# A change to a kernel

A Trainium2 kernel in raw Bass. Each change is traced through the code before it is run; then its result is given, and at the end why.

## The inputs

From the reference program:

~~~python
D_MODEL = 2048
BATCH = 1
SEQ = 256
DEPTH = 1
MIX_WIDTH = D_MODEL
RWKV_HEAD_DIM = 64
RWKV_WIDTH = MIX_WIDTH // 2
RWKV_HEADS = RWKV_WIDTH // RWKV_HEAD_DIM
DECAY_LORA = 64
AAA_LORA = 64
GATE_LORA = 160
DIFF_HEAD_DIM = 64
DIFF_V_DIM = 2 * DIFF_HEAD_DIM
DIFF_WIDTH = MIX_WIDTH // 2
DIFF_HEADS = DIFF_WIDTH // DIFF_V_DIM
DIFF_QK_WIDTH = 2 * DIFF_HEADS * DIFF_HEAD_DIM
Q_BLOCK = 128
ROPE_THETA = 10000.0
D_FF = ((8 * D_MODEL // 3 + 255) // 256) * 256
N_BRANCHES = 2
NORM_EPS = 1e-6
RWKV_GN_EPS = 64e-5
SUBLN_EPS = 1e-5
RWKV_SEG_SIZES = (RWKV_WIDTH, RWKV_WIDTH, RWKV_WIDTH, DECAY_LORA, DECAY_LORA, AAA_LORA, AAA_LORA, GATE_LORA)
RWKV_COLS = sum(RWKV_SEG_SIZES)
DIFF_COLS = 2 * DIFF_QK_WIDTH + DIFF_WIDTH
GATE_COLS = N_BRANCHES * D_MODEL
IN_COLS = RWKV_COLS + DIFF_COLS + GATE_COLS
kernel_name = 'hybrid_rwkv7_diffattn_macaron_encoder'
~~~

The reference program's inputs, by name, type and shape:

~~~text
x: float32 [1, 256, 2048]
ffn1_pre_g: float32 [1, 2048]
ffn1_w_gu: float32 [1, 2048, 11264]
ffn1_w_down: float32 [1, 5632, 2048]
ffn1_post_g: float32 [1, 2048]
mix_pre_g: float32 [1, 2048]
w_in: float32 [1, 2048, 10656]
mu_prev: float32 [1, 3488]
mu_next: float32 [1, 3488]
w0: float32 [1, 2, 1024]
w_up: float32 [1, 2, 64, 1024]
a0: float32 [1, 2, 1024]
a_up: float32 [1, 2, 64, 1024]
g_up: float32 [1, 160, 1024]
k_k: float32 [1, 1024]
k_a: float32 [1, 1024]
r_k: float32 [1, 16, 64]
gn_w: float32 [1, 1024]
gn_b: float32 [1, 1024]
lambda_q1: float32 [1, 64]
lambda_k1: float32 [1, 64]
lambda_q2: float32 [1, 64]
lambda_k2: float32 [1, 64]
subln_g: float32 [1, 128]
w_branch_a: float32 [1, 1024, 2048]
w_branch_b: float32 [1, 1024, 2048]
w_out: float32 [1, 2048, 2048]
mix_post_g: float32 [1, 2048]
ffn2_pre_g: float32 [1, 2048]
ffn2_w_gu: float32 [1, 2048, 11264]
ffn2_w_down: float32 [1, 5632, 2048]
ffn2_post_g: float32 [1, 2048]
~~~

## The kernel

This version passes the check below. Parts that the changes do not touch are left out, as marked.

~~~python
import math
from contextlib import ExitStack
import numpy as np
import concourse.bass as bass
from concourse import mybir
F32 = mybir.dt.float32
F32R = mybir.dt.float32r
ALU = mybir.AluOpType
ACT = mybir.ActivationFunctionType
AX = mybir.AxisListType
P = 128
D = 2048
T = 256
NT = T // P
KB = D // P
FF = ((8 * D // 3 + 255) // 256) * 256
CW = 512
# ... lines 18 to 21 left out
NPAIR = 8
# ... lines 23 to 26 left out
RCOLS = 3 * RW + 4 * LORA + GLORA
DCOLS = 3 * 1024
NBLK = -(-RCOLS // P)
C = 64
NC_ = T // C
NM = 2 * NPAIR
# ... lines 33 to 37 left out
QSLOTS = 1 + NM * 3 * NC_ + 2 * NC_
# ... lines 39 to 44 left out
R_F1, R_MIX, R_F2, R_MUP, R_MUN, R_W0 = 0, 16, 32, 48, 76, 104
# ... lines 46 to 66 left out
def layer(nc, a, out):
# ... lines 68 to 83 left out
    class Pass:
# ... lines 85 to 94 left out
        def uses(self, i, u):
            return (self.q0 + i * self.unroll + u) // 2 if isinstance(i, int) else \
                i * (self.unroll // 2) + (self.q0 + u) // 2
        def pair(self, u):
            return (self.q0 + u) % 2
# ... lines 100 to 107 left out
        ps = []
# ... lines 109 to 114 left out
    p_rw = Pass(6, 8, 2, CW, lambda i, u, j: rows_cols(wi, 0, j, (2 * i + u) * CW, CW))
    p_rw7 = Pass(1, 8, 1, RCOLS - 6 * CW, lambda i, u, j: rows_cols(wi, 0, j, 6 * CW, RCOLS - 6 * CW))
    p_dif = Pass(6, 8, 2, CW, lambda i, u, j: rows_cols(wi, 0, j, RCOLS + (2 * i + u) * CW, CW))
    p_gate = Pass(8, 8, 2, CW, lambda i, u, j: rows_cols(wi, 0, j, RCOLS + DCOLS + (2 * i + u) * CW, CW))
    p_br = Pass(8, 4, 2, CW, lambda i, u, j: rows_cols((w_branch_a[0], w_branch_b[0])[u], 0, j, i * CW, CW))
    p_out = Pass(4, 8, 2, CW, lambda i, u, j: rows_cols(w_out[0], 0, j, (2 * i + u) * CW, CW))
    ffn2 = make_ffn(ffn[1])
    passes = [p for g in ffn1 for p in g] + [p_rw, p_rw7, p_dif, p_gate, p_br, p_out] + [p for g in ffn2 for p in g]
# ... lines 123 to 126 left out
    gate_dram = scratch("gate_dram", (T, 2 * D))
# ... lines 128 to 130 left out
    n_dram = scratch("n_dram", (2, NM, NC_, C, C))
    z_dram = scratch("z_dram", (2, NM, NC_, C, C))
    ctx = ExitStack()
    with ctx:
# ... lines 135 to 138 left out
        ps = ctx.enter_context(nc.psum_tensor("ps", [P, 8, 512], F32))
# ... lines 140 to 149 left out
        headsum = kc[:, K_HEAD:K_MN]
        def room(*names):
            scope = ExitStack()
            tiles = [sb(scope, *n) for n in names]
            return scope, tiles
        def ffn_room(tag):
            return room(("h" + tag, [P, NT, D]), ("f" + tag, [P, NT, D]),
                        ("hthi" + tag, [P, 24, T], F32R), ("htlo" + tag, [P, 24, T], F32R),
                        ("sg" + tag, [P, NT, CW]), ("hm" + tag, [P, NT, CW]), ("gain" + tag, [P, D]))
        s1, F1 = ffn_room("1")
        vrows = F1[1]
        s1.close()
        s_proj, (proj, ybuf, vst, lgd, gupa, gupb, sqb, s16, gst, selt1) = room(
            ("proj", [P, NT, NBLK * P]), ("ybuf", [P, 2, T + 2]), ("vst", [P, 2, T]),
# ... lines 164 to 166 left out
        s_q, (q, beta, pend) = room(("q", [P, QSLOTS, C]), ("beta", [P, NM, T]), ("pend", [P, NM, NC_]))
        s_rk, (rr, kr, kkn, wup, aup, lwa) = room(
            ("rr", [P, NPAIR, T]), ("kr", [P, NPAIR, T]), ("kkn", [P, NPAIR, T]),
            ("wup", [P, RW]), ("aup", [P, RW]), ("lwa", [P, 2, T]))
        bst, vb1 = (q[:, QSLOTS - 8 + 4 * i:QSLOTS - 4 + 4 * i, :].rearrange("p c t -> p (c t)") for i in range(2))
        s_e, (dst_a, tz, ie, eie, ld, aa, kd, kds, nst) = room(
            ("dst_a", [P, 2, NT, CW]), ("tz", [P, 2, T]), ("ie", [P, 2, T]), ("eie", [P, 3, T]), ("ld", [P, T]), ("aa", [P, T]), ("kd", [P, T]),
            ("kds", [P, T]), ("nst", [P, 2, NC_, C]))
        s_e.close()
        s_rk.close()
        s_z, (z, zt, gst_g) = room(("z", [P, C, C]), ("zt", [P, 32 * 32]), ("gst_g", [P, 2, NT, CW]))
        s_z.close()
        s_r, (zs, vb, vrev, mb, wt, gh, sv, ik, oc) = room(
            ("zs", [P, NM * NC_, C]), ("vb", [P, T]), ("vrev", [P, T]), ("mb", [P, 2, NC_, 4 * C]),
            ("wt", [P, 2, NC_, 2 * C]), ("gh", [P, 2, 2 * NC_, 2 * C]), ("sv", [P, 2, NC_, 2 * C]), ("ik", [P, NC_, 2 * C]), ("oc", [P, NPAIR, T]))
        s_r.close()
        s_q.close()
        s_y, (ythi, ytlo) = room(("ythi", [P, 16, T], F32R), ("ytlo", [P, 16, T], F32R))
        s_qkv, (qk, va, pa, pb) = room(("qk", [P, NT, 2 * RW]), ("va", [P, NT, RW]), ("pa", [P, RW]), ("pb", [P, RW]))
        s_n, (osq, o16, selt2, bo, gg) = room(
            ("osq", [P, 2, T]), ("o16", [NH, 4, T]), ("selt2", [NH, NPAIR * P]), ("bo", [P, NPAIR, T]), ("gg", [P, NPAIR, T]))
        s_n.close()
        s_t, (ra, rb, qt_, kt_, lamv, lamb, mx, su, pex, am, amt, ov, oj, os_) = room(
# ... lines 190 to 195 left out
        s_m, (gbuf, mg, mt) = room(("gbuf", [P, 2, 2, NT, CW]), ("mg", [P, NT, D]), ("mt", [P, NT, CW]))
        s_m.close()
        s_y.close()
        s2, F2 = ffn_room("2")
# ... lines 200 to 204 left out
        pair_free = [sem("pair_free0"), sem("pair_free1")]
# ... lines 206 to 213 left out
        st_out = [sem("st_out0"), sem("st_out1")]
# ... lines 215 to 220 left out
        za_mm, za_act, ex_in, ex_out, aa_ready, ra_ready, q_ready = (
            sem(n) for n in ("za_mm", "za_act", "ex_in", "ex_out", "aa_ready", "ra_ready", "q_ready"))
        bon_in, bon_mm, bon_st, bon_out, v1_in = (sem(n) for n in ("bon_in", "bon_mm", "bon_st", "bon_out", "v1_in"))
        n_mm, n_st, z_in, z_done, z_out, zs_in = (sem(n) for n in ("n_mm", "n_st", "z_in", "z_done", "z_out", "zs_in"))
        n_out = [sem("n_out0"), sem("n_out1")]
# ... lines 226 to 247 left out
        def slot_of(p, u, j):
            return (p.n0 + u * p.slots + j) % RING
        def walk(eng, p, slot, hooks=(), carried=(), skip=0):
            def turn(i, first):
# ... lines 252 to 276 left out
        def filler(steps):
            def fill(k):
                for _ in range(k):
                    next(steps, None)
# ... lines 281 to 293 left out
        def _(sp):
# ... lines 295 to 312 left out
        def _(act):
# ... lines 314 to 318 left out
            def split_hi(p):
                def slot(n, i, u, j):
                    s = slot_of(p, u, j)
                    k = p.n0 + u * p.slots + j
                    act.wait_ge(landed[s], i * (16 * p.unroll * p.slots // RING) + 16 * (k // RING + 1))
# ... lines 324 to 327 left out
            def ahead(p):
                for k in range(RING):
                    split_hi(p)(p.n0 + k, 0, 0, k)
            def sum_squares(nth, e, src, junk):
                for t in range(NT):
                    nc.scalar.activation(junk, src[:, t, :], ACT.Square,
                                         accum_out=sm[:, 6 * e + t:6 * e + t + 1]).then_inc(ss_ready, 1)
                    if t + 1 < NT:
                        act.wait_ge(ss_ready, NT * nth + t + 1)
            def transposed_hi(e, col):
                for k in range(KB):
# ... lines 339 to 342 left out
                    else:
                        nc.scalar.activation(uhi[:, k, :], bank, ACT.Identity,
                                             scale=vec[:, col + k:col + k + 1]).then_inc(ut_hi, 1)
            def chunk_squares(p, nth, F):
                def fn(i, u):
                    c = 2 * i + u
                    act.wait_ge(pair_free[p.pair(u)], p.uses(i, u) + 1)
                    if not (isinstance(c, int) and 4 * nth + c == 0):
                        act.wait_ge(fs_ready, 4 * nth + c)
# ... lines 352 to 356 left out
            def feed_forward(w, F, groups, e, pre_split):
                h, f, hthi, htlo, sg, hm, gain = F
                def group(g, gu, dn, carried):
                    f0, f1 = FF_GROUPS[g]
                    fb = w * FFC + f0
                    def silu(i):
                        if not (isinstance(i, int) and gu.uses(i, 1) == 0):
                            act.wait_ge(pair_free[gu.pair(1)], gu.uses(i, 1))
# ... lines 365 to 368 left out
                        last.then_inc(pair_free[gu.pair(0)], 1)
# ... lines 370 to 385 left out
            act.dma_start(F1[0][:, :, :], x[0].rearrange("(t p) d -> p t d", p=P)).then_inc(x_in, 16)
            ahead(passes[0])
            act.wait_ge(x_in, 16)
            junk1 = F1[2][:, 0:8, :].rearrange("p k t -> p (k t)")
            junk2 = F2[2][:, 0:8, :].rearrange("p k t -> p (k t)")
# ... lines 391 to 394 left out
            sum_squares(0, 0, F1[0], junk1)
            act.wait_ge(rstd_ready, 1)
            feed_forward(0, F1, ffn1, 0, True)
            ahead(p_rw)
            transposed_hi(1, R_MIX)
            sum_squares(1, 2, F1[0], junk1)
            act.wait_ge(rstd_ready, 3)
            def to_proj(p, c0):
                def fn(i, u):
                    act.wait_ge(slots_used, p.end(i, u))
                    for t in range(NT):
                        last = nc.scalar.activation(proj[:, t, bass.ds((p.unroll * i + u) * CW + c0, p.width)],
                                                    ps[:, 2 * p.pair(u) + t, 0:p.width], ACT.Identity, scale=rstd(2, t))
                    last.then_inc(pair_free[p.pair(u)], 1)
                return fn
            def to_stage(p, tile, func, before):
                def fn(i, u):
                    act.wait_ge(slots_used, p.end(i, u))
                    b = p.pair(u)
                    if not (isinstance(i, int) and i + before == 0):
                        act.wait_ge(st_out[b], 16 * i + 16 * before)
                    for t in range(NT):
                        last = nc.scalar.activation(tile[:, b, t, :], ps[:, 2 * b + t, :], func, scale=rstd(2, t))
                    last.then_inc(pair_free[b], 1)
                return fn
            act.wait_ge(h_saved, 16)
            carried = walk(act, p_rw, split_hi(p_rw), each_chunk(p_rw, to_proj(p_rw, 0)), (), skip=RING)
            carried = walk(act, p_rw7, split_hi(p_rw7), each_chunk(p_rw7, to_proj(p_rw7, 6 * CW)), carried)
            for _, fn in carried:
                fn()
            dif_out = to_stage(p_dif, dst_a, ACT.Identity, 0)
            first_gates = [lambda k=k: split_hi(p_gate)(p_gate.n0 + k, 0, 0, k) for k in range(RING)]
            fill = filler(in_steps(p_dif, split_hi(p_dif), each_chunk(p_dif, dif_out),
                                   first_gates[:-1] + [lambda: (first_gates[-1](), dif_out(2, 1))]))
            fill(LEAD + BEFORE_SHIFT)
            for n in range(NBLK):
# ... lines 431 to 435 left out
                fill(IN_SHIFT[n % 2])
# ... lines 437 to 441 left out
            for b in range(NPAIR):
# ... lines 443 to 448 left out
                fill(IN_KK[b % 2])
            act.wait_ge(kk_max, 1)
            nc.scalar.activation(s16[:, 1, :], s16[:, 0, :], ACT.Sqrt).then_inc(kk_sqrt, 1)
            for b in range(NPAIR):
# ... lines 453 to 455 left out
                nc.scalar.activation(gst[:, b % 2, :], ps[:, 4 + b % 2, 0:T], ACT.Copy).then_inc(g_st, 1)
                fill(IN_G[b % 2])
# ... lines 458 to 463 stand in the diff
                if m:
                    act.wait_ge(aa_ready, m)
                for w, col in ((0, D_W0), (1, D_A0)):
                    last = nc.scalar.activation(tz[:, w, :], ps[:, 4 + m % 2, w * T:(w + 1) * T], ACT.Tanh, scale=0.5,
                                                bias=vecd[:, col + 8 * d + b:col + 8 * d + b + 1])
                last.then_inc(za_act, 1)
                act.wait_ge(ex_in, m + 1)
                if m:
                    act.wait_ge(q_ready, m)
                    act.wait_ge(ra_ready, 2 * m)
# ... lines 474 to 479 stand in the diff
                fn()
            ahead(p_br)
            act.wait_ge(zs_in, 32)
            for b in range(2):
                act.wait_ge(st_out[b], 16 * 7)
# ... lines 485 to 496 left out
            for m in range(NM):
                if m + 1 < NM:
# ... lines 499 to 551 left out
            ahead(p_out)
            transposed_hi(2, None)
            for _, fn in walk(act, p_out, split_hi(p_out), each_chunk(p_out, chunk_squares(p_out, 1, F2)), (), skip=RING):
                fn()
            ahead(ffn2[0][0])
            transposed_hi(3, R_F2)
            sum_squares(2, 4, F2[0], junk2)
            act.wait_ge(rstd_ready, 5)
            feed_forward(1, F2, ffn2, 4, True)
        @block.vector
        def _(dve):
# ... lines 563 to 568 left out
            def split_lo(p):
                def slot(n, i, u, j):
                    s = slot_of(p, u, j)
                    dve.wait_ge(hi_ready, n + 1)
                    V.tensor_tensor(wlo[:, s, :, 0:p.width], raw[:, s, :, 0:p.width],
                                    whi[:, s, :, 0:p.width].bitcast(F32), ALU.subtract).then_inc(lo_ready, 1)
                return slot
            def ahead(p):
                for k in range(RING):
                    split_lo(p)(p.n0 + k, 0, 0, k)
            def mean_square(nth, e):
                dve.wait_ge(ss_ready, NT * (nth + 1))
                V.tensor_scalar(sm[:, MS[e]], sm[:, SS[e]], 1.0 / D, EPS, ALU.mult, ALU.add).then_inc(ms_ready, 1)
            def times_gain(p, nth, F):
                def fn(i, u):
                    c = 2 * i + u
                    dve.wait_ge(fs_ready, 4 * nth + c + 1)
                    dve.wait_ge(gain_in, 16 * (nth + 1))
                    f = F[1][:, :, bass.ds(c * CW, CW)]
                    V.tensor_tensor(f, f, F[6][:, bass.ds(c * CW, CW)].unsqueeze(1).broadcast_to((P, NT, CW)),
                                    ALU.mult).then_inc(fg_ready, 1)
                return fn
# ... lines 591 to 598 stand in the diff
                        V.tensor_tensor(ulo[:, k, :], bank, hi, ALU.subtract).then_inc(ut_lo, 1)
# ... lines 600 to 612 stand in the diff
                    for t in range(NT):
                        hc = h[:, t, c * CW:(c + 1) * CW]
                        V.scalar_tensor_tensor(out=hc, in0=f[:, t, c * CW:(c + 1) * CW], scalar=rstd(e, t), in1=hc,
                                               op0=ALU.mult, op1=ALU.add).then_inc(h_ready, 1)
            def feed_forward(w, F, groups, e):
                h, f, hthi, htlo, sg, hm, gain = F
                def group(g, gu, dn, carried):
                    f0, f1 = FF_GROUPS[g]
                    fb = w * FFC + f0
                    def times_up(i):
                        dve.wait_ge(pair_free[gu.pair(0)], gu.uses(i, 0) + 1)
                        dve.wait_ge(slots_used, gu.end(i, 1))
                        for t in range(NT):
                            last = V.scalar_tensor_tensor(out=hm[:, t, :], in0=ps[:, 2 * gu.pair(1) + t, :],
                                                          scalar=rstd(e, t), in1=sg[:, t, :], op0=ALU.mult, op1=ALU.mult)
                        last.then_inc(pair_free[gu.pair(1)], 1)
# ... lines 629 to 635 left out
                    def to_f(i, u):
                        dve.wait_ge(slots_used, dn.end(i, u))
                        for t in range(NT):
                            dst, src = f[:, t, bass.ds((2 * i + u) * CW, CW)], ps[:, 2 * dn.pair(u) + t, :]
                            last = V.tensor_tensor(dst, dst, src, ALU.add) if g else V.tensor_copy(dst, src)
                        last.then_inc(pair_free[dn.pair(u)], 1)
                    carried = walk(dve, gu, split_lo(gu), [(3, 1, times_up), (9, 1, h_lo)], carried,
                                   skip=RING if g == 0 else 0)
                    carried = walk(dve, dn, split_lo(dn), each_chunk(dn, to_f) + (gain_hooks(dn, 2 * w, F) if g else []), carried)
# ... lines 645 to 650 left out
            ahead(passes[0])
# ... lines 652 to 658 left out
            V.tensor_scalar(vecd[:, 60:68], vec[:, R_KA:R_KA + 8], 0.5, None, ALU.mult)
            V.tensor_scalar(vecd[:, 68:76], vec[:, R_KA:R_KA + 8], -0.5, 1.0, ALU.mult, ALU.add)
            V.tensor_scalar(vecd[:, 76:77], vec[:, R_SUB:R_SUB + 1], 1.0 - LAM_INIT, None, ALU.mult).then_inc(vec_ready, 1)
# ... lines 662 to 670 stand in the diff
            fill = filler(in_steps(p_dif, split_lo(p_dif), [],
                                   [lambda k=k: split_lo(p_gate)(p_gate.n0 + k, 0, 0, k) for k in range(RING)]))
            fill(LEAD + BEFORE_SHIFT)
# ... lines 674 to 677 left out
            for n, j in enumerate(BLOCKS):
# ... lines 679 to 691 left out
                fill(IN_SHIFT[n % 2])
# ... lines 693 to 695 left out
            fill(sum(IN_KK) * NPAIR // 2)
# ... lines 697 to 700 left out
            fill(sum(IN_G) * NPAIR // 2)
# ... lines 702 to 711 left out
            def n_evac(m):
                dve.wait_ge(n_mm, m + 1)
                if m >= 2:
                    dve.wait_ge(n_out[m % 2], 32 * (m // 2))
                V.tensor_tensor(nst[:, m % 2, :, :], ps[:, 6 + m % 2, 0:T].rearrange("p (c t) -> p c t", c=NC_),
                                kc[:, K_MN:K_M1].unsqueeze(1).broadcast_to((P, NC_, C)), ALU.mult).then_inc(n_st, 1)
            def bonus(b):
                dve.wait_ge(bon_mm, b + 1)
# ... lines 720 to 726 stand in the diff
                r_, k_, kk_ = rr[:, b, sgn], kr[:, b, sgn], kkn[:, b, sgn]
                dve.wait_ge(za_act, m + 1)
                link(V.tensor_scalar(ld[:, :], tz[:, 0, :], -0.5 * DECAY, -0.5 * DECAY, ALU.mult, ALU.add))
# ... lines 730 to 741 left out
                if d == 0:
                    if b:
                        dve.wait_ge(bon_mm, b)
                    link(V.tensor_copy(kds[:, :], kd[:, :]))
                else:
                    link(V.tensor_tensor(kds[:, :], kds[:, :], kd[:, ::-1], ALU.add))
                    V.scalar_tensor_tensor(out=kds[:, :], in0=kds[:, :], scalar=vec[:, R_RK + b:R_RK + b + 1],
# ... lines 749 to 755 left out
                V.tensor_copy(pend[:, m, :], ch(eie[:, 0, :])[:, :, C - 1]).then_inc(q_ready, 1)
                if m:
                    n_evac(m - 1)
# ... lines 759 to 768 stand in the diff
                    link(V.memset(ones, 1.0))
                    return
                if s >= C - 1:
                    return
                n = C - 1 - s
                prod = zt[:, 0:s * n].rearrange("p (c t) -> p c t", c=s)
                rest = z[:, 0:s, s + 1:C]
                link(V.tensor_tensor(prod, z[:, 0:s, s:s + 1].broadcast_to((P, s, n)),
                                     z[:, s:s + 1, s + 1:C].broadcast_to((P, s, n)), ALU.mult))
                if s == C - 2:
# ... lines 779 to 788 stand in the diff
            V.memset(sv[0:C, 1, 0, :], 0.0).then_inc(sv_zero, 1)
            def ends(m):
                if m >= 2:
                    dve.wait_ge(gh_mm, 2 * (m - 1))
                at = 1 + 3 * NC_ * NM + NC_ * (m % 2)
# ... lines 794 to 818 left out
                    V.tensor_copy(oc[:, b, :], src).then_inc(o_ready, 1)
            for m in range(2):
                ends(m)
                masked_ab(m)
            masked_gh(0)
            for m in range(NM):
                if m + 2 < NM:
                    ends(m + 2)
                    masked_ab(m + 2)
                to_oc(m)
                dve.wait_ge(o_ready, m + 1)
                if m + 1 < NM:
# ... lines 831 to 854 left out
            for t in range(NT):
# ... lines 856 to 864 left out
            def maps(g):
                for v2 in range(2):
# ... lines 867 to 873 left out
                    pair = mx[:, 2 * v2:2 * v2 + 2, :]
                    V.tensor_scalar(pair, pair, -0.125, None, ALU.mult).then_inc(mx_ready, 1)
                for v2 in range(2):
# ... lines 877 to 879 left out
                    pair = su[:, 2 * v2:2 * v2 + 2, :]
                    link(V.reciprocal(pair, pair))
                    link(V.tensor_tensor(pair[:, :, 1], pair[:, :, 1], lamb[:, 5:6].broadcast_to((P, 2)), ALU.mult))
# ... lines 883 to 905 left out
            def merge_a(i, u=0):
                dve.wait_ge(slots_used, p_br.end(i, 0))
                dve.wait_ge(gt_in[i % 2], 32 * (i // 2 + 1))
                for t in range(NT):
                    last = V.tensor_tensor(mg[:, t, i * CW:(i + 1) * CW], ps[:, 2 * p_br.pair(0) + t, :],
                                           gbuf[:, i % 2, 0, t, :], ALU.mult)
                last.then_inc(pair_free[p_br.pair(0)], 1)
            def merge_b(i, u=1):
                dve.wait_ge(slots_used, p_br.end(i, 1))
                for t in range(NT):
                    last = V.tensor_tensor(mt[:, t, :], ps[:, 2 * p_br.pair(1) + t, :], gbuf[:, i % 2, 1, t, :], ALU.mult)
                last.then_inc(pair_free[p_br.pair(1)], 1)
                dve.wait_ge(pair_free[p_br.pair(1)], p_br.uses(i, 1) + 1)
# ... lines 919 to 921 left out
            for i in range(4):
                for k in range(8):
                    if i or k >= RING:
                        split_lo(p_br)(p_br.n0 + 8 * i + k, 0, 2 * i + k // 4, k % 4)
# ... lines 926 to 930 left out
            ahead(p_out)
            transposed_lo(2, None)
            def out_to_f(i, u):
                dve.wait_ge(slots_used, p_out.end(i, u))
                for t in range(NT):
                    last = V.tensor_copy(F2[1][:, t, bass.ds((2 * i + u) * CW, CW)], ps[:, 2 * p_out.pair(u) + t, :])
                last.then_inc(pair_free[p_out.pair(u)], 1)
# ... lines 938 to 946 stand in the diff
            post_norm(5, 2, F2, 0.5)
        @block.tensor
        def _(pe):
            mm = nc.tensor.matmul
            def product(p, hi, lo, ready=None):
                def slot(n, i, u, j):
                    s = slot_of(p, u, j)
                    first = isinstance(i, int) and i == 0 and u == 0
                    if first and ready is not None:
                        ready(j)
                    if j == 0 and not (isinstance(i, int) and p.uses(i, u) == 0):
                        pe.wait_ge(pair_free[p.pair(u)], p.uses(i, u))
                    pe.wait_ge(lo_ready, n + 1)
                    for k in range(SB):
                        a, b = hi(u, SB * j + k), lo(u, SB * j + k)
                        for t in range(NT):
                            o = ps[:, 2 * p.pair(u) + t, 0:p.width]
                            at, bt = a[:, t * P:(t + 1) * P], b[:, t * P:(t + 1) * P]
                            w_, l_ = whi[:, s, k, 0:p.width], wlo[:, s, k, 0:p.width]
                            mm(o, at, w_, start=(j == 0 and k == 0), stop=False)
                            mm(o, at, l_, start=False, stop=False)
                            last = mm(o, bt, w_, start=False, stop=(j == p.slots - 1 and k == SB - 1))
                    last.then_inc(slots_used, 1)
                return slot
            def from_u(p, e):
                return product(p, lambda u, k: uhi[:, k, :], lambda u, k: ulo[:, k, :],
                               (lambda j: pe.wait_ge(ut_lo, ut_base(e) + SB * (j + 1))) if e is not None else None)
            def transpose_u(e, src, nth):
                for k in range(KB):
                    if nth and k % (CW // P) == 0:
                        pe.wait_ge(h_ready, H_PARTS * (nth - 1) + NT * (k // (CW // P) + 1))
                    if k >= 4:
                        pe.wait_ge(ut_lo, ut_base(e) + k - 3)
                    for t in range(NT):
                        last = nc.tensor.transpose(ps[:, 4 + k % 4, t * P:(t + 1) * P], src[:, t, k * P:(k + 1) * P], ident)
                    last.then_inc(ut_done, 1)
            def feed_forward(w, F, groups, e):
                h, f, hthi, htlo, sg, hm, gain = F
                def group(g, gu, dn, carried):
                    f0, f1 = FF_GROUPS[g]
                    fb = w * FFC + f0
                    def turn_h(i):
                        pe.wait_ge(pair_free[gu.pair(1)], gu.uses(i, 1) + 1)
                        if not (isinstance(i, int) and fb + i == 0):
                            pe.wait_ge(ht_lo, 2 * (fb + i))
                        for b in range(2):
                            for k in range(2):
                                for t in range(NT):
# ... lines 995 to 998 left out
                    def h_ready_(j):
                        if j == 0:
                            pe.wait_ge(ht_lo, 2 * (fb + f1 - f0 - 1))
                        if j == dn.slots - 2:
# ... lines 1003 to 1016 left out
            transpose_u(0, F1[0], 0)
            feed_forward(0, F1, ffn1, 0)
            transpose_u(1, F1[0], 1)
            for p in (p_rw, p_rw7):
                walk(pe, p, from_u(p, 1 if p is p_rw else None))
            fill = filler(in_steps(p_dif, from_u(p_dif, None), [], []))
            fill(BEFORE_SHIFT)
            pe.wait_ge(pair_free[p_rw7.pair(0)], p_rw7.uses(0, 0) + 1)
            pe.wait_ge(pair_free[p_rw.pair(1)], p_rw.uses(2, 1) + 1)
            for n, j in enumerate(BLOCKS):
# ... lines 1027 to 1029 left out
                for t in range(NT):
                    last = nc.tensor.transpose(ps[0:w, 4 + n % 4, t * P:(t + 1) * P], proj[:, t, j * P:j * P + w], ident)
                last.then_inc(sh_t, 1)
                fill(IN_SHIFT[n % 2])
            for b in range(NPAIR):
                pe.wait_ge(kk_sq, b + 1)
                mm(ps[0:NH, 6, 0:T], kc[:, K_SEL + NH * b:K_SEL + NH * (b + 1)], sqb[:, b % 2, :],
                   start=(b == 0), stop=(b == NPAIR - 1)).then_inc(kk_sum, 1)
                fill(IN_KK[b % 2])
            pe.wait_ge(gd_ready, 1)
            pe.wait_ge(par_in, 16 * 5)
            for b in range(NPAIR):
# ... lines 1042 to 1044 left out
                mm(o, gupa[:, b * P:(b + 1) * P], lgd[:, 0, :], start=True, stop=False)
                mm(o, gupb[:, b * P:(b + 1) * P], lgd[0:32, 1, :], start=False, stop=True).then_inc(g_mm, 1)
                fill(IN_G[b % 2])
            pe.wait_ge(kk_rec, 1)
            for b in range(NPAIR):
                if b >= 2:
                    pe.wait_ge(kk_ready, b - 1)
                mm(ps[:, 6 + b % 2, 0:T], selt1[:, b * P:(b + 1) * P], s16[:, 0, :], start=True, stop=True).then_inc(kk_bc, 1)
            def low_rank(m):
# ... lines 1054 to 1061 stand in the diff
                mm(ps[:, 4 + m % 2, T:2 * T], aup[rows, b * P:(b + 1) * P], lwa[rows, 1, sgn],
                   start=True, stop=True).then_inc(za_mm, 1)
            def n_products(m):
                pe.wait_ge(q_ready, m + 1)
                pe.wait_ge(ra_ready, 2 * m + 2)
                if m >= 2:
                    pe.wait_ge(n_st, m - 1)
                else:
                    pe.wait_ge(kk_ready, NPAIR)
                for c in range(NC_):
                    for h in range(2):
                        r = slice(C * h, C * (h + 1))
                        last = mm(ps[r, 6 + m % 2, c * C:(c + 1) * C], beta[r, m, c * C:(c + 1) * C],
# ... lines 1075 to 1080 left out
            for m in range(NM):
                fill(IN_CHUNKS[m % 2])
                n_products(m)
# ... lines 1084 to 1091 stand in the diff
            pe.wait_ge(zs_in, 32)
            for b in range(2):
                pe.wait_ge(pair_free[b], (p_gate.q0 + 8 - b + 1) // 2)
            def alpha_beta(m, c):
# ... lines 1096 to 1100 left out
                dd = 1 + 3 * NC_ * NM + NC_ * (m % 2) + c
                for h in range(2):
                    r = slice(C * h, C * (h + 1))
                    o = ps[r, c // 2, (c % 2) * 4 * C:(c % 2 + 1) * 4 * C]
                    mm(o[:, 0:2 * C], beta[r, m, c * C:(c + 1) * C], q[r, at:dd + 1:dd - at, :], start=True, stop=True)
                    last = mm(o[:, 2 * C:4 * C], q[r, at + 2, :], q[r, 0:at + 2:at + 1, :], start=True, stop=True)
                if c % 2:
                    last.then_inc(ab_mm, 1)
            def values_t(m):
# ... lines 1110 to 1117 left out
                for c in range(NC_):
                    last = mm(ps[C:P, 2, c * P:(c + 1) * P], vt[:, c * C:(c + 1) * C], ident, start=True, stop=True)
                last.then_inc(vt_mm, 1)
            def w_products(m):
# ... lines 1122 to 1124 left out
                for c in range(NC_):
                    for h in range(2):
                        r = slice(C * h, C * (h + 1))
                        last = mm(ps[r, 3, c * P:(c + 1) * P], zs[r, NC_ * m + c, :], mb[r, m % 2, c, 2 * C:4 * C],
                                  start=True, stop=True)
                last.then_inc(w_mm, 1)
            def gh_products(m):
# ... lines 1132 to 1135 left out
                for c in range(NC_):
                    at = 1 + 3 * (NC_ * m + c)
                    dd = 1 + 3 * NC_ * NM + NC_ * (m % 2) + c
                    for h in range(2):
                        r = slice(C * h, C * (h + 1))
                        o = ps[:, 4 + h, c * P:(c + 1) * P]
                        mm(o, wt[r, m % 2, c, :], mb[r, m % 2, c, 0:2 * C], start=True, stop=False)
                        last = mm(o, ik[r, c, :], q[r, at:dd + 1:dd - at, :], start=False, stop=True)
                        if c == NC_ - 1:
                            last.then_inc(gh_mm, 1)
            def recur(m, c):
# ... lines 1147 to 1154 left out
                if c < NC_ - 1:
                    for h in range(2):
                        last = mm(ps[0:C, 6, h * C:(h + 1) * C], gh[:, m % 2, NC_ * h + c, C:2 * C],
                                  sv[:, m % 2, c, h * C:(h + 1) * C], start=True, stop=True)
                    last.then_inc(s_mm, 1)
                for h in range(2):
                    last = mm(ps[C * h:C * (h + 1), 7, c * C:(c + 1) * C], sv[:, m % 2, c, h * C:(h + 1) * C],
# ... lines 1162 to 1181 left out
            pe.wait_ge(ab_ready, 2 * NM)
            pe.wait_ge(o_ready, NM)
# ... lines 1184 to 1189 left out
            for b in range(NPAIR):
                if b >= 4:
                    pe.wait_ge(gn_cent, b - 3)
                mm(ps[:, 4 + b % 4, 0:T], selt2[:, b * P:(b + 1) * P], o16[:, 0, :], start=True, stop=True).then_inc(gn_bc, 1)
# ... lines 1194 to 1198 left out
            for b in range(NPAIR):
                if b >= 4:
                    pe.wait_ge(ya_y, b - 3)
                mm(ps[:, 4 + b % 4, 0:T], selt2[:, b * P:(b + 1) * P], o16[:, 3, :], start=True, stop=True).then_inc(gn_bc2, 1)
            pe.wait_ge(ya_y, NPAIR)
            pe.wait_ge(roped, 2 * NT)
            pe.wait_ge(k_roped, 2 * NT)
# ... lines 1206 to 1265 left out
            transpose_u(3, F2[0], 2)
            feed_forward(1, F2, ffn2, 3)
        @block.gpsimd
        def _(pool):
# ... lines 1270 to 1278 left out
            def gain(F, g):
                pool.dma_start(F[6][:, :], g.partition_broadcast(P)).then_inc(gain_in, 16)
# ... lines 1281 to 1286 left out
            gain(F1, ffn[0][3][0])
# ... lines 1288 to 1290 left out
            pool.dma_start(h_dram.rearrange("(t p) d -> p t d", p=P), F1[0][:, :, :]).then_inc(h_saved, 16)
# ... lines 1292 to 1296 left out
            def store_chunk(c):
                b = p_dif.pair(c % 2)
                pool.wait_ge(pair_free[b], p_dif.uses(c // 2, c % 2) + 1)
                pool.dma_start(dif_dram[:, c * CW:(c + 1) * CW].rearrange("(t p) n -> p t n", p=P),
                               dst_a[:, b, :, :]).then_inc(st_out[b], 16)
            def stores():
                for n in range(p_dif.chunks * p_dif.slots):
                    if n and n % p_dif.slots == 0:
                        store_chunk(n // p_dif.slots - 1)
                    yield
            fill = filler(stores())
            fill(BEFORE_SHIFT + (NBLK - NPAIR) // 2 * sum(IN_SHIFT))
            for b in range(NPAIR):
                pool.wait_ge(shifted, NBLK - NPAIR + b + 1)
                pool.dma_start(v_dram[b], vst[:, b % 2, :]).then_inc((v_out0, v_out1)[b % 2], 16)
                fill(IN_SHIFT[b % 2])
            fill(sum(IN_KK) * NPAIR // 2)
            for b in range(NPAIR):
                pool.wait_ge(g_st, b + 1)
                pool.dma_start(g_dram[b], gst[:, b % 2, :]).then_inc(g_out[b % 2], 16)
                fill(IN_G[b % 2])
            pool.wait_ge(v_out0, 16 * 4)
            pool.wait_ge(v_out1, 16 * 4)
# ... lines 1320 to 1330 stand in the diff
                    if b:
                        pool.wait_ge(bon_st, b)
                    pool.dma_start(vb1[:, :], v_dram[b]).then_inc(v1_in, 16)
                sgn = slice(None, None, -1) if d else slice(None)
                s0 = 1 + 3 * NC_ * m
                qv = q[:, s0:s0 + 3 * NC_, :].rearrange("p (c w) t -> p c w t", w=3)
                ch = lambda a: a.rearrange("p (c t) -> p c t", c=NC_)
# ... lines 1338 to 1351 stand in the diff
            pool.wait_ge(n_out[1], 32 * (NM // 2))
            pool.wait_ge(bon_out, 16 * NPAIR)
            pool.dma_start(z[:, :, :].rearrange("p c t -> p (c t)"),
                           n_dram.rearrange("h m c s t -> (h m c) (s t)")).then_inc(z_in, 16)
            for i in range(p_gate.turns):
                for u in range(2):
                    b = p_gate.pair(u)
                    pool.wait_ge(pair_free[b], p_gate.uses(i, u) + 1)
                    c0 = (2 * i + u) * CW
                    pool.dma_start(gate_dram[:, c0:c0 + CW].rearrange("(t p) n -> p t n", p=P),
                                   gst_g[:, b, :, :]).then_inc(st_out[b], 16)
            pool.wait_ge(z_done, 1)
            pool.dma_start(z_dram.rearrange("h m c s t -> (h m c) (s t)"),
                           z[:, :, :].rearrange("p c t -> p (c t)")).then_inc(z_out, 16)
            pool.wait_ge(z_out, 16)
            pool.wait_ge(st_out[0], 16 * 7)
            pool.wait_ge(st_out[1], 16 * 7)
            for h in range(2):
                pool.dma_start(zs[C * h:C * (h + 1), :, :],
                               z_dram[h].rearrange("m c s t -> s (m c) t")).then_inc(zs_in, 16)
            pool.wait_ge(zs_in, 32)
            def kappas(m):
                if m:
                    pool.wait_ge(gh_mm, 2 * m)
                at = 1 + 3 * NC_ * m
# ... lines 1377 to 1391 left out
            kappas(NM - 1)
            pool.wait_ge(gh_mm, 2 * NM)
# ... lines 1394 to 1400 left out
            for t in range(NT):
# ... lines 1402 to 1411 left out
            gates = gate_dram.rearrange("(t p) (w n) -> p w t n", p=P, w=2)
# ... lines 1413 to 1419 left out
            pool.dma_start(F2[0][:, :, :], h_dram.rearrange("(t p) d -> p t d", p=P)).then_inc(h_back, 16)
            gain(F2, mix_post_g[0])
# ... lines 1422 to 1424 left out
            gain(F2, ffn[1][3][0])
            inverse_norm(5)
            for c in range(D // CW):
                cols = slice(c * CW, (c + 1) * CW)
                pool.wait_ge(h_ready, 2 * H_PARTS + NT * (c + 1))
                pool.dma_start(out[0].rearrange("(t p) d -> p t d", p=P)[:, :, cols], F2[0][:, :, cols]).then_inc(out_done, 16)
# ... lines 1431 to 1449 left out
~~~

## The check

Each version is built for the chip and then run in the instruction-level simulator with its race detector on. The run must end, and the outputs must be finite and agree with the reference within bounds. A version can fail by a data race, a semaphore race, a deadlock, NaN or inf, wrong values, a read of memory that it has not written, or a refusal by the build. The simulator fills memory that was never written with NaN and refuses most reads of bytes that still belong to an earlier tile.

## Change 1, to the kernel above

~~~diff
--- before.py
+++ after.py
@@ -458,6 +458,11 @@
             act.wait_ge(kk_ready, NPAIR)
             act.wait_ge(g_out[0], 16 * (NPAIR // 2))
             act.wait_ge(g_out[1], 16 * (NPAIR // 2))
+            n_out_dst = n_dram.rearrange("h m c s t -> h m s c t")
+            def stage_out(m):
+                act.wait_ge(n_st, m + 1)
+                for h in range(2):
+                    act.dma_start(n_out_dst[h, m], nst[C * h:C * (h + 1), m % 2, :, :]).then_inc(n_out[m % 2], 16)
             for m in range(NM):
                 b, d = m // 2, m % 2
                 act.wait_ge(za_mm, m + 1)
@@ -474,6 +479,10 @@
                 nc.scalar.activation(eie[:, 0:2, :], ie[:, :, :], ACT.Exp)
                 nc.scalar.activation(eie[:, 2, :], ie[:, 0, :], ACT.Exp, scale=-1.0).then_inc(ex_out, 1)
                 fill(IN_CHUNKS[m % 2])
+                if m >= 2:
+                    stage_out(m - 2)
+            stage_out(NM - 2)
+            stage_out(NM - 1)
             fill(1)
             carried = walk(act, p_gate, split_hi(p_gate), each_chunk(p_gate, to_stage(p_gate, gst_g, ACT.Sigmoid, 3)), (), skip=RING)
             for _, fn in carried:
@@ -591,8 +600,10 @@
             def gain_hooks(p, nth, F):
                 fn = times_gain(p, nth, F)
                 return [(5, 1, lambda i: fn(i, 1)), (p.slots + 5, 0, lambda i: fn(i, 0))]
-            def transposed_lo(e, col):
+            def transposed_lo(e, col, first=None):
                 for k in range(KB):
+                    if first is not None and k in (6, 10):
+                        split_lo(first)(first.n0 + (2 if k == 6 else 3), 0, 0, 2 if k == 6 else 3)
                     dve.wait_ge(ut_hi, ut_base(e) + k + 1)
                     bank, hi = ps[:, 4 + k % 4, 0:T], uhi[:, k, :].bitcast(F32)
                     if col is None:
@@ -600,13 +611,16 @@
                     else:
                         V.scalar_tensor_tensor(out=ulo[:, k, :], in0=bank, scalar=vec[:, col + k:col + k + 1], in1=hi,
                                                op0=ALU.mult, op1=ALU.subtract).then_inc(ut_lo, 1)
-            def post_norm(e, nth, F, weight):
+            def post_norm(e, nth, F, weight, first=None):
                 h, f = F[0], F[1]
                 dve.wait_ge(fs_ready, 4 * (nth + 1))
                 link(V.tensor_reduce(sm[:, SS[e]], sm[:, QS].rearrange("p (t c) -> p t c", t=NT), AX.X, ALU.add))
                 V.tensor_scalar(sm[:, MS[e]], sm[:, SS[e]], 1.0 / D / weight ** 2, EPS / weight ** 2,
                                 ALU.mult, ALU.add).then_inc(ms_ready, 1)
                 times_gain(None, nth, F)(1, 1)
+                if first is not None:
+                    for k in range(2):
+                        split_lo(first)(first.n0 + k, 0, 0, k)
                 dve.wait_ge(rstd_ready, e + 1)
                 dve.wait_ge(fg_ready, 4 * (nth + 1))
                 for c in range(D // CW):
@@ -662,9 +676,8 @@
             mean_square(0, 0)
             dve.wait_ge(rstd_ready, 1)
             feed_forward(0, F1, ffn1, 0)
-            post_norm(1, 0, F1, 0.5)
-            ahead(p_rw)
-            transposed_lo(1, R_MIX)
+            post_norm(1, 0, F1, 0.5, p_rw)
+            transposed_lo(1, R_MIX, p_rw)
             mean_square(1, 2)
             for p in (p_rw, p_rw7):
                 walk(dve, p, split_lo(p), [], (), skip=RING if p is p_rw else 0)
@@ -720,7 +733,7 @@
                 dve.wait_ge(v1_in, 16 * (b + 1))
                 if b:
                     dve.wait_ge(bon_out, 16 * b)
-                V.tensor_tensor(bst[:, :], ps[:, 5, 0:T], vb1[:, :], ALU.mult).then_inc(bon_st, 1)
+                V.tensor_tensor(bst[:, :], ps[:, 7, T:2 * T], vb1[:, :], ALU.mult).then_inc(bon_st, 1)
             for m in range(NM):
                 b, d = m // 2, m % 2
                 sgn = slice(None, None, -1) if d else slice(None)
@@ -759,10 +772,13 @@
                 if d == 0 and b:
                     bonus(b - 1)
                 fill(IN_CHUNKS[d])
-            fill(1)
             n_evac(NM - 1)
             bonus(NPAIR - 1)
+            fill(1)
             ones = z[:, :, :].rearrange("p c t -> p (c t)")[:, 0:C * C:C + 1]
+            def steps_before(k):
+                first, last = 8, slots - 11
+                return min(max(k - first, 0) * (C - 1) // (last - first), C - 1)
             def step(s):
                 if s == 0:
                     dve.wait_ge(z_in, 16)
@@ -779,10 +795,12 @@
                     V.tensor_tensor(rest, rest, prod, ALU.add).then_inc(z_done, 1)
                 else:
                     link(V.tensor_tensor(rest, rest, prod, ALU.add))
-            for k in range(p_gate.chunks * p_gate.slots):
+            slots = p_gate.chunks * p_gate.slots
+            for k in range(slots):
                 if k >= RING:
                     split_lo(p_gate)(p_gate.n0 + k, 0, k // p_gate.slots, k % p_gate.slots)
-                step(k)
+                for s in range(steps_before(k), steps_before(k + 1)):
+                    step(s)
             ahead(p_br)
             dve.wait_ge(zs_in, 32)
             V.memset(sv[0:C, 0, 0, :], 0.0)
@@ -938,9 +956,8 @@
             carried = walk(dve, p_out, split_lo(p_out), each_chunk(p_out, out_to_f) + gain_hooks(p_out, 1, F2), (), skip=RING)
             carried[0][1]()
             dve.wait_ge(h_back, 16)
-            post_norm(3, 1, F2, 1.0)
-            ahead(ffn2[0][0])
-            transposed_lo(3, R_F2)
+            post_norm(3, 1, F2, 1.0, ffn2[0][0])
+            transposed_lo(3, R_F2, ffn2[0][0])
             mean_square(2, 4)
             dve.wait_ge(rstd_ready, 5)
             feed_forward(1, F2, ffn2, 4)
@@ -1054,8 +1071,6 @@
                 b, d = m // 2, m % 2
                 if m >= 2:
                     pe.wait_ge(za_act, m - 1)
-                if m == 2 * (m // 2) + 1 and b:
-                    pe.wait_ge(bon_st, b)
                 rows = slice(LORA * d, LORA * (d + 1))
                 sgn = slice(None, None, -1) if d else slice(None)
                 mm(ps[:, 4 + m % 2, 0:T], wup[rows, b * P:(b + 1) * P], lwa[rows, 0, sgn], start=True, stop=True)
@@ -1084,8 +1099,9 @@
                 if m % 2:
                     b = m // 2
                     pe.wait_ge(bon_in, b + 1)
-                    pe.wait_ge(za_act, m + 1)
-                    mm(ps[:, 5, 0:T], headsum[:, :], kds[:, :], start=True, stop=True).then_inc(bon_mm, 1)
+                    if b:
+                        pe.wait_ge(bon_st, b)
+                    mm(ps[:, 7, T:2 * T], headsum[:, :], kds[:, :], start=True, stop=True).then_inc(bon_mm, 1)
                 if m + 2 < NM:
                     low_rank(m + 2)
             walk(pe, p_gate, from_u(p_gate, None))
@@ -1320,11 +1336,6 @@
             pool.wait_ge(g_out[0], 16 * 4)
             pool.wait_ge(g_out[1], 16 * 4)
             pool.wait_ge(kk_ready, NPAIR)
-            n_out_dst = n_dram.rearrange("h m c s t -> h m s c t")
-            def stage_out(m):
-                pool.wait_ge(n_st, m + 1)
-                for h in range(2):
-                    pool.dma_start(n_out_dst[h, m], nst[C * h:C * (h + 1), m % 2, :, :]).then_inc(n_out[m % 2], 16)
             for m in range(NM):
                 b, d = m // 2, m % 2
                 if d == 0:
@@ -1338,14 +1349,11 @@
                 pool.wait_ge(ex_out, m + 1)
                 G.tensor_tensor(qv[:, :, 0, :], ch(rr[:, b, sgn]), ch(eie[:, 0, :]), ALU.mult).then_inc(ra_ready, 1)
                 G.tensor_tensor(qv[:, :, 2, :], ch(kkn[:, b, sgn]), ch(eie[:, 1, :]), ALU.mult).then_inc(ra_ready, 1)
-                if m:
-                    stage_out(m - 1)
                 if d == 0 and b:
                     pool.wait_ge(bon_st, b)
                     pool.dma_start(bonus_dram[b - 1], bst[:, :]).then_inc(bon_out, 16)
                 fill(IN_CHUNKS[d])
             store_chunk(p_dif.chunks - 1)
-            stage_out(NM - 1)
             pool.wait_ge(bon_st, NPAIR)
             pool.dma_start(bonus_dram[NPAIR - 1], bst[:, :]).then_inc(bon_out, 16)
             pool.wait_ge(n_out[0], 32 * (NM // 2))
~~~

### Trace

1. Hunks, in order.
 - ACT gets `stage_out(m)`: reads `nst`, writes `n_dram`, waits `n_st`, increments `n_out`. It is called with m-2 at the end of trip m and twice after the loop, before `fill(1)`.
 - DVE `transposed_lo` and `post_norm` take `first`, which spreads four `split_lo` calls (`raw`, `whi`, `wlo`, `lo_ready`).
 - Callers for `p_rw` drop `ahead(p_rw)`.
 - `bonus` reads `ps[:, 7, T:2*T]` instead of bank 5.
 - DVE `fill(1)` moves behind `n_evac(NM-1)` and `bonus(NPAIR-1)`. `steps_before` is new.
 - The z steps are redistributed over the gate slots.
 - Callers for `ffn2[0][0]` drop their `ahead`.
 - PE `low_rank` loses its `bon_st` wait.
 - The bonus matmul moves to bank 7, columns T:2T. It loses `za_act` and gains `bon_st`.
 - Pool loses `stage_out` and its calls.

2. Does `stage_out` on ACT close a cycle? On trip m, ACT waits `n_st >= m-1`, given by `n_evac(m-2)` in DVE trip m-1. That call needs `n_out` from stage_out(m-4), which ACT issued on trip m-2.
 First use: at m=2, ACT needs `n_st >= 1`, from n_evac(0) in DVE trip 1, which has no `n_out` wait.
 Middle: at m=9, ACT needs `n_st >= 8`, so n_evac(7) in DVE trip 8, which waits `n_out[1] >= 96`, meaning slices 1, 3 and 5. Slice 5 was issued at the end of ACT trip 7.
 Last: stage_out(15) needs `n_st >= 16`, so n_evac(15). That waits `n_out[1] >= 224`, whose last member is slice 13, issued at the end of ACT trip 15. Every arrow points backward.

3. Does the moved `fill(1)` matter? ACT now has stage_out(15) before its own `fill(1)`, which gives the last `hi_ready` of that prefix. With DVE's `fill(1)` left in front of `n_evac(NM-1)`, each could have waited for the other. The diff puts `n_evac(NM-1)` first, so DVE reaches n_evac(15) without that increment. Pool's `store_chunk(p_dif.chunks - 1)` waits on ACT's last `dif_out`; `bonus(7)` needs `bon_out >= 112`, and its seventh store is issued in Pool trip 14. No cycle appears.

4. `n_out` counts: two DMAs of 16 per slice give 32, and eight slices per parity give 256, which matches Pool's `32 * (NM // 2)`. A parity's next pair is issued only after its `n_st`, which follows DVE's wait for the previous 32. Only full counts are waited on, as the Trainium skill's DMA page requires.

5. Could `nst` be overwritten by a later tile while ACT's DMA reads it? In floats from the end of `s_q`, `s_rk` takes 8704. `nst` starts at 8704+2048+512+512+768+1024 = 13568. `z`, `zt` and `gst_g` end at 4096+1024+2048 = 7168. There is no overlap.

6. Spread splits: two calls in `post_norm`, then index 2 at k=6 and index 3 at k=10, give four increments of `lo_ready` in order. `RING` is not printed; p_br's `k % 4` and `skip=RING` fit four. ACT still performs `ahead(p_rw)` before `transposed_hi`, with no wait on this DVE sequence among its printed lines, so the `hi_ready` waits are met. PE consumes these slots after the transposes. The count holds if `RING` is four; nothing printed contradicts that.

7. z steps: `slots` is 8*8 = 64, `first` 8, `last` 53. At k=8, steps_before(9) = 63//45 = 1, so step 0 runs. At k=30, 22*63//45 = 30 and 23*63//45 = 32, so steps 30 and 31 run. At k=52, steps_before(53) = 63, which ends with step 62 and `z_done`. All 63 run once, in order. Step 0 still waits `z_in`, which Pool starts before the gate stores.

8. Bank 7 now holds two things: `n_products` for odd m in columns 0:T (`ps[r, 6 + m % 2, ...]`), and the bonus in T:2T. All four quadrants are touched by both. The PSUM page of the Trainium skill says a TensorE write and a VectorE read in the same bank and quadrant collide even at disjoint columns, so bank order is required.
 First direction: may n_products(2b+1) write while `bonus(b-1)` reads? `bonus(b-1)` runs in DVE trip 2b, and PE waits `q_ready >= 2b+2`, incremented later in trip 2b+1. Ordered.

9. Second direction: does the bonus matmul of odd m overlap n_evac(m), which reads `ps[:, 7, 0:T]`? For m=1, n_evac(1) runs in DVE trip 2. There d == 0 and b = 1, so `dve.wait_ge(bon_mm, b)` precedes the kds copy and therefore precedes n_evac(1). Ordered. For m=13, trip 14 waits `bon_mm >= 7` the same way.

10. The last, m=15, has no trip 16. DVE leaves the loop and calls `n_evac(NM - 1)`, whose waits are `n_mm >= 16` and `n_out[1] >= 224`. Neither is `bon_mm`; that wait stands in `bonus(NPAIR - 1)`, one call later.
 PE, after n_products(15) increments `n_mm`, goes straight to `pe.wait_ge(bon_in, b + 1)` with 8, then `pe.wait_ge(bon_st, b)` with 7, then `mm(ps[:, 7, T:2*T], ...)`. `bon_in` 8 comes from the kds product in the else branch of DVE trip 15, before `q_ready` 16. `bon_st` 7 comes from `bonus(6)` in trip 14. Both are already met when n_products(15) starts, since it needs `q_ready >= 16`.
 So n_mm=16 releases DVE's bank 7 read just as PE writes bank 7.

11. Could anything else order them? The `n_out` chain runs through slice 13, from n_evac(13), and does not involve `bon_mm` 8. ACT's trip 15 does not read `bon_mm` in its printed lines. The moved `fill(1)` stands after both calls. In the other order, PE has no wait on `n_st` 16 before the matmul. The old code wrote the bonus into bank 5, behind `za_act`, so this pair was in different banks. Nothing orders it now.

12. Remaining: the dropped `bon_st` in `low_rank` belonged to bank 5, which the bonus no longer uses; `za_act >= m-1` still guards that bank. Later users of bank 7 follow `zs_in`, which follows `bon_out` and so `bon_st` 8.

13. Weighing: queues, counts and z steps hold. One pair stays open, the final n_evac(15) read of bank 7 against the last bonus matmul's write to it, released at nearly the same moment. The columns are disjoint, so a bytes-only detector would stay silent; by bank it is a conflict. The forecast is a PSUM bank conflict reported as a data race.

Verdict before the run: it fails with a data race (chance of passing: 30 in 100).

### Result

The version failed with a data race.

~~~text
PsumBankConflict: PSUM bank conflict (core 0): DVE READ(ps) and the earlier PE WRITE(ps) both use PSUM bank 7, partitions 0-31, and nothing orders them: the earlier instruction is PE instruction #4826 and engine DVE is only synchronized with PE instructions through #4825.
Prior Instruction I-11856 :  PE Matmult wait:S[bon_st]>=7 out=[dt.float32@ps_set+3840:[[4096, 128], [1, 256]]] in=[dt.float32@kds_set:[[256, 128], [1, 256]], dt.float32@kc_set+256:[[1216, 128], [1, 128]]] start_tensor_calc=True stop_tensor_calc=True tile_size=(128, 128) tile_position=(0, 0)  update:S[bon_mm]++1
Current Instruction I-6290 : DVE TensorTensor wait:S[n_out1]>=224 out=[dt.float32@nst_set+256:[[512, 128], [1, 256]]] in=[dt.float32@ps_set+3584:[[4096, 128], [1, 256]], dt.float32@kc_set+384:[[1216, 128], [0, 4], [1, 64]]] op=AluOpType.mult  update:S[n_st]++1
~~~

## Trying a fix

Step 10 of the trace found this fault. PE #4826 is the m=15 bonus matmul into `ps[:, 7, T:2 * T]`, and the DVE reader is `n_evac(NM - 1)`, whose `n_out1` wait of 224 orders nothing on PE. A repair can supply `bon_mm` 8 before that read.

~~~diff
--- before.py
+++ after.py
@@ -773,4 +773,5 @@
                     bonus(b - 1)
                 fill(IN_CHUNKS[d])
+            dve.wait_ge(bon_mm, NPAIR)
             n_evac(NM - 1)
             bonus(NPAIR - 1)
~~~

The wait orders the m=15 matmul before the bank 7 read, as `bon_mm` already does in trips 2 to 14. That matmul needs `bon_in` 8, `bon_st` 7 and `n_products(15)`, all reachable before `n_evac(NM - 1)`, so no cycle arises and no count changes. What remains is a fault that this conflict hid, in the `stage_out` move, the spread splits or the regrouped z steps; their printed counts hold, so a pass is likely. Chance of passing: 86 in 100.

The patched version passed the check.

The pass confirms the named pair and shows no second fault in this version, which was not run on a chip. The wait cures the fault and keeps the whole change, giving up only an overlap of the last `n_evac` with the last bonus matmul, which the bank rule forbids anyway. A PE wait for `n_st` 16 before that matmul would be another place; it was not tried.

## Why change 1 failed

The deciding rule, from the PSUM page of the Trainium skill and the check's message, is order per bank and quadrant, not per address. In the passing kernel the bonus had bank 5, behind `za_act`, while `n_evac` reads banks 6 and 7, so the two never met in one bank. By that page a chip is harmed too: an overlapping TensorE write and VectorE read raise `PSUM_COLLISION` even at disjoint columns (not run).

The trace in hindsight. Step 10 decided it, and the message names exactly its pair. Step 9 rightly cleared the earlier odd slices, and step 11 found no other ordering.

Step 6 rested on the unprinted `RING`, and step 10's increment of `bon_in` stands in left-out lines. The patched version keeps the ACT `stage_out`, the moved `fill(1)`, the spread splits and the z schedule, and it passed, which agrees with steps 2, 3, 6 and 7, though no run tested those hunks alone.

To carry over. When a matmul output moves into spare columns of a PSUM bank that another engine reads or writes, check every access of that engine to the same bank and quadrant against the new write. Trace the epilogue after the loop separately, where a wait of the next trip that ordered the pair can be missing.
